# A change to a kernel

A Trainium2 kernel in Tile. Each change is traced through the code before it is run; then its result is given, and at the end why.

## The inputs

From the reference program:

~~~python
D_MODEL = 1024
BATCH = 1
SEQ = 1024
DEPTH = 1
D_MIX = 2 * D_MODEL
CONV_W = D_MIX // 4
CONV_K = 31
RET_W = D_MIX // 4
RET_HEADS = 4
RET_HD = RET_W // RET_HEADS
RET_CHUNK = 128
MLA_W = D_MIX // 2
MLA_HEADS = 8
MLA_V_HD = MLA_W // MLA_HEADS
MLA_NOPE = 128
MLA_ROPE = 64
MLA_Q_RANK = 384
MLA_KV_RANK = 256
ATTN_BLOCK = 128
ROPE_BASE = 10000.0
EPS = 1e-6
OFF_RET = 2 * CONV_W
OFF_QLAT = OFF_RET + 3 * RET_W
OFF_KVLAT = OFF_QLAT + MLA_Q_RANK
OFF_KROPE = OFF_KVLAT + MLA_KV_RANK
OFF_GATE = OFF_KROPE + MLA_ROPE
N_IN = OFF_GATE + D_MIX
SPLIT_POINTS = (OFF_RET, OFF_QLAT, OFF_KVLAT, OFF_KROPE, OFF_GATE)
kernel_name = "hybrid_conv_retention_mla_encoder"
_drawn_inputs = setup_inputs
def setup_inputs(seed: int = 0) -> dict:
    key = jax.random.key(seed)
    ks = jax.random.split(key, 16)
    f32 = jnp.float32
    nrm = lambda k, shape, s: jax.random.normal(k, shape, f32) * s
    base_logit = jnp.log(2.0 ** (5.0 + jnp.arange(RET_HEADS, dtype=f32)) - 1.0)
    return {
        "x": nrm(ks[0], (BATCH, SEQ, D_MODEL), 1.0),
        "norm_g": 1.0 + nrm(ks[1], (DEPTH, D_MODEL), 0.02),
        "w_in": nrm(ks[2], (DEPTH, D_MODEL, N_IN), D_MODEL ** -0.5),
        "conv_dw_w": nrm(ks[3], (DEPTH, CONV_K, CONV_W), CONV_K ** -0.5),
        "conv_dw_b": nrm(ks[4], (DEPTH, CONV_W), 0.02),
        "conv_ln_g": 1.0 + nrm(ks[5], (DEPTH, CONV_W), 0.02),
        "conv_ln_b": nrm(ks[6], (DEPTH, CONV_W), 0.02),
        "ret_decay_logit": base_logit[None, None, :] + nrm(ks[7], (DEPTH, 2, RET_HEADS), 0.1),
        "mla_qa_g": 1.0 + nrm(ks[8], (DEPTH, MLA_Q_RANK), 0.02),
        "mla_w_uq": nrm(ks[9], (DEPTH, MLA_Q_RANK, MLA_HEADS * (MLA_NOPE + MLA_ROPE)), MLA_Q_RANK ** -0.5),
        "mla_kva_g": 1.0 + nrm(ks[10], (DEPTH, MLA_KV_RANK), 0.02),
        "mla_w_ukv": nrm(ks[11], (DEPTH, MLA_KV_RANK, MLA_HEADS * (MLA_NOPE + MLA_V_HD)), MLA_KV_RANK ** -0.5),
        "w_out": nrm(ks[12], (DEPTH, D_MIX, D_MODEL), D_MIX ** -0.5),
        "final_g": 1.0 + nrm(ks[13], (D_MODEL,), 0.02),
    }
def setup_inputs(seed=0):
    import zlib
    import numpy as np
    out = dict(_drawn_inputs(seed))
    spreads = {}
    factors = {'norm_g': 4.117,
     'conv_dw_b': 8.0,
     'conv_ln_g': 8.0,
     'conv_ln_b': 8.0,
     'mla_qa_g': 8.0,
     'mla_kva_g': 8.0,
     'final_g': 2.739}
    for name, (base, spread) in spreads.items():
        noise = np.random.default_rng([zlib.crc32(name.encode()), seed]).standard_normal(out[name].shape)
        drawn = base * np.exp(spread * noise) if base else spread * noise
        out[name] = __import__('jax').numpy.asarray(drawn.astype(out[name].dtype))
    for name, factor in factors.items():
        out[name] = (out[name] * factor).astype(out[name].dtype)
    return out
~~~

## The kernel

This version passes the check below. Parts that the changes do not touch are left out, as marked.

~~~python
from contextlib import ExitStack
import numpy as np
import concourse.bass as bass
import concourse.tile as tile
from concourse import bass_isa, mybir
F32 = mybir.dt.float32
F32R = mybir.dt.float32r
AF = mybir.ActivationFunctionType
ALU = mybir.AluOpType
AX = mybir.AxisListType
ADD, SUB, MUL, MAX = ALU.add, ALU.subtract, ALU.mult, ALU.max
P = 128
S = 1024
D = 1024
KT = D // P
HS = 512
CONV_K = 31
HALO = CONV_K // 2
NC_CONV = 4
RH = 4
C = 128
NCH = S // C
MH = 8
QT = 3
KVT = 2
NG = 16
EPS = 1e-6
KSCALE = 128.0 ** -0.5
SM_SCALE = 192.0 ** -0.5
UW = 256
NU = 21
PV_F32 = (0, 2, 4, 6)
S_BUFS = 18
P_BUFS = 2
NWA = 5
NYA = 5
LTB = 3
PRO = ["up", "up", "pv", "qk", "qk", "pp"]
LATP = [(i, h) for i in range(5) for h in range(2)]
MAIN2 = ["pp", "pp"]
BG2 = ["qk", "up", "qk", "up", "qk", "pv"]
T18, T19 = 8, 8
XN = [4, 1, 1, 1, 1, 1, 1, 1]
LASTC = [(0, 0, HS), (1, 0, 256), (1, 256, HS)]
POOL_SPLIT = range(4, 11)
V_G, V_CW, V_CB, V_LG, V_LB, V_QG, V_KG = 0, 8, 132, 136, 140, 144, 147
NV = 149
def body(tc, xT, x, w_in, w_uqn, w_uqr, w_uk, w_uv, w_out, vecs, decay, final_g,
         t_ret, t_mla, t_idx, t_iota, idm, out):
    nc = tc.nc
    act, dve, pool, pe, sp = nc.scalar, nc.vector, nc.gpsimd, nc.tensor, nc.sync
    def stt(eng, o, a, s, b, op0, op1):
        eng.scalar_tensor_tensor(o, a, s, b, op0=op0, op1=op1)
    def tt(eng, o, a, b, op):
        eng.tensor_tensor(o, a, b, op=op)
    def split_l(eng, lo, src, hi, scale=1.0):
        stt(eng, lo, src, scale, hi.bitcast(F32), MUL, SUB)
    root = ExitStack()
    const = root.enter_context(tc.tile_pool(name="const", bufs=1, side="left"))
    psp = root.enter_context(tc.tile_pool(name="psum", bufs=1, space=bass.MemoryType.PSUM))
    PSB = {"qk": 3, "pp": 2, "pv": 1, "up": 2}
    cnt = [0]
    def ps(tag):
        cnt[0] += 1
        return psp.tile([P, HS], F32, name=f"ps{cnt[0]}", tag=tag, bufs=PSB[tag])
    MAIN = ["qk", "pp", "qk", "pp", "qk"]
    BG = ["up", "up", "pv"]
    rr = {"m": 0, "b": 0}
    def ps_main():
        rr["m"] += 1
        return ps(MAIN[rr["m"] % len(MAIN)])
    def ps_bg():
        rr["b"] += 1
        return ps(BG[rr["b"] % len(BG)])
    def mk(pl, shape, dt=F32, tag=None, bufs=None):
        cnt[0] += 1
        kw = {} if bufs is None else {"bufs": bufs}
        return pl.tile(shape, dt, name=f"{tag}{cnt[0]}", tag=tag, **kw)
    r_dram = tc.dram_tile([S], F32, name="r_dram")
    g_dram = [tc.dram_tile([P, S], F32, name=f"g_dram{i}") for i in range(NG)]
    y_dram = [tc.dram_tile([P, S], F32, name=f"y_dram{i}") for i in range(NG)]
    l_dram = [tc.dram_tile([P, S], F32, name=f"l_dram{i}") for i in range(QT + KVT + 1)]
    vec = mk(const, [P, NV], tag="vec")
# ... lines 84 to 86 left out
    cwh = mk(const, [P, NC_CONV * CONV_K], tag="cwh")
    def rsqrt_col(o, a, scale, eps):
        pool.tensor_scalar(o, a, scale, eps, op0=MUL, op1=ADD)
        n = o.shape[-1]
        pool.tensor_tensor(o, o, eps_c[:, :n], op=ALU.pow)
    p1x = ExitStack()
    p1 = p1x.enter_context(tc.tile_pool(name="p1", bufs=1, side="left"))
    xH = [mk(p1, [P, S], F32R, tag=f"xH{k}") for k in range(KT)]
    xL = [mk(p1, [P, S], F32R, tag=f"xL{k}") for k in range(KT)]
    rbc = mk(p1, [P, S], tag="rbc")
    w_v = w_in.rearrange("(k p) c -> p k c", p=P)
    r0x = ExitStack()
    r0 = r0x.enter_context(tc.tile_pool(name="r0", bufs=1, side="right"))
    cvx = ExitStack()
    cv = cvx.enter_context(tc.tile_pool(name="cv", bufs=1, side="right"))
    ssx = mk(cv, [P, S], tag="cm")
    def load_x(k, n):
        tf = mk(cv, [P, S + 2 * HALO], tag="hp", bufs=4)[:, :S]
        g = vec[:, V_G + k:V_G + k + 1]
        for i in range(n):
            c = slice(i * S // n, (i + 1) * S // n)
            sp.dma_start(tf[:, c], xT[k * P:(k + 1) * P, c])
            if k == 0 and i == 0:
                pool.dma_start(vec, vecs)
                w0[0][2](0, 1)
            act.activation(xH[k][:, c], tf[:, c], AF.Identity, scale=g)
            split_l(dve, xL[k][:, c], tf[:, c], xH[k][:, c], g)
        xraw.append(tf)
    def sq_x(k):
        tf = xraw[k]
        if k == 0:
            act.activation(ssx, tf, AF.Square)
        else:
            act.activation(tf, tf, AF.Square)
            tt(pool, ssx, ssx, tf, ADD)
    xraw = []
    def load_w(u, g, steps=()):
        hi = mk(p1, [P, 4, UW], F32R, tag="wh", bufs=4)
        lo = mk(p1, [P, 4, UW], F32R, tag="wl", bufs=4)
        t = mk(p1, [P, 4, UW], tag="wraw", bufs=2)
        def piece(a, b):
            sp.dma_start(t[:, a:b], w_v[:, g * 4 + a:g * 4 + b, u * UW:(u + 1) * UW])
            act.copy(hi[:, a:b], t[:, a:b])
            split_l(dve, lo[:, a:b], t[:, a:b], hi[:, a:b])
        if steps is None:
            return hi, lo, piece
        sp.dma_start(t, w_v[:, g * 4:g * 4 + 4, u * UW:(u + 1) * UW])
        act.copy(hi, t)
        if u in POOL_SPLIT:
            tt(pool, lo, t, hi.bitcast(F32), SUB)
        else:
            split_l(dve, lo, t, hi)
        return hi, lo
    def load_unit(u):
        pr = [load_w(u, 0), load_w(u, 1)]
        return [(pr[k // 4][0][:, k % 4, :], pr[k // 4][1][:, k % 4, :]) for k in range(KT)]
    def mm3(o, sh, sl, mh, ml, first, last, skip=False):
        pe.matmul(o, sh, mh, start=first, stop=False, skip_group_check=skip)
        pe.matmul(o, sh, ml, start=False, stop=False, skip_group_check=skip)
        pe.matmul(o, sl, mh, start=False, stop=last, skip_group_check=skip)
    a_half = {}
    def ev_conv(ci, hp):
        def ev(t, h, o):
            hs = slice(h * HS, (h + 1) * HS)
            if t == 0:
                a = mk(cv, [P, HS], tag="ca", bufs=4)
                dve.tensor_tensor(a, o, rbc[:, hs], op=MUL)
                a_half[ci, h] = a
            else:
                b = mk(cv, [P, HS], tag="cb", bufs=2)
                dve.tensor_tensor(b, o, rbc[:, hs], op=MUL)
                act.activation(b, b, AF.Tanh, scale=0.5)
                stt(dve, hp[:, HALO + h * HS:HALO + (h + 1) * HS], b, 1.0, a_half[ci, h], ADD, MUL)
        return ev
    def ev_gate(gi):
        def ev(t, h, o):
            hs = slice(h * HS, (h + 1) * HS)
            a = mk(p1, [P, HS], tag="ga", bufs=2)
            dve.tensor_tensor(a, o, rbc[:, hs], op=MUL)
            act.activation(a, a, AF.Silu)
            sp.dma_start(g_dram[gi + t][:, hs], a)
        return ev
    gpool = [p1, "ga", 2]
    def ev_gate_t(gi):
        def ev(t, h, o):
            hs = slice(h * HS, (h + 1) * HS)
            a = mk(gpool[0], [P, HS], tag=gpool[1], bufs=gpool[2])
            gpool[:] = gpool[3:] + gpool[:3]
            stt(dve, a, o, 0.5, rbc[:, hs], MUL, MUL)
            act.activation(o, a, AF.Tanh)
            stt(dve, a, o, 1.0, a, ADD, MUL)
            sp.dma_start(g_dram[gi + t][:, hs], a)
        return ev
    bg = []
    def tick(n):
        while n > 0 and bg:
            g = bg.pop(0)
            try:
                next(g)
                n -= 1
                if g in rrobin:
                    bg.append(g)
                else:
                    bg.insert(0, g)
            except StopIteration:
                pass
    rrobin = []
    def drain():
        tick(1 << 30)
    def run_unit(u, w, ev, nxt, per, hook=None):
        res = None
        for t in range(2):
            for h in range(2):
                o = ps(first8.pop(0)) if first8 else ps_main()
                for k in range(KT):
                    if rrobin:
                        tick((k + 1) * per // KT - k * per // KT)
                    wh, wl = w[k]
                    mm3(o, wh[:, t * P:(t + 1) * P], wl[:, t * P:(t + 1) * P],
                        xH[k][:, h * HS:(h + 1) * HS], xL[k][:, h * HS:(h + 1) * HS],
                        k == 0, k == KT - 1)
                if t == 0 and h == 0 and nxt < NU:
                    res = load_unit(nxt)
                ev(t, h, o)
                if not rrobin:
                    tick(per)
                if hook is not None and t == 0 and h == 0:
                    hook()
        return res
# ... lines 216 to 240 left out
    for i in range(NC_CONV):
# ... lines 242 to 245 left out
        accs.append(mk(cv, [P, S], tag="acc", bufs=4))
    def row_rsqrt(ss, scale, eps, o, d):
        col = mk(const, [P, KT], tag="rrc", bufs=2)
        sp.dma_start(col, ss[0:1, :].rearrange("o (p n) -> o p n", n=KT))
        rsqrt_col(col, col, scale, eps)
        sp.dma_start(d.rearrange("(p n) -> p n", n=KT), col)
        if o is not None:
            sp.dma_start(o, d.rearrange("(o s) -> o s", o=1).to_broadcast([P, S]))
    def allsum(t):
        for h in range(2):
            pool.partition_all_reduce(t[:, h * HS:(h + 1) * HS], t[:, h * HS:(h + 1) * HS], P, bass_isa.ReduceOp.add)
# ... lines 257 to 266 left out
    act.activation(e1, e1, AF.Exp, scale=-1.0)
# ... lines 268 to 271 left out
    NT = 9
# ... lines 273 to 282 left out
    def conv_gen(ci):
        hp, acc = hps[ci], accs[ci]
        wv = cwh[:, ci * CONV_K:(ci + 1) * CONV_K]
        dve.tensor_scalar(acc, hp[:, 0:S], wv[:, 0:1], vec[:, V_CB + ci:V_CB + ci + 1], op0=MUL, op1=ADD)
        yield
        for j in range(1, CONV_K):
            stt(dve, acc, hp[:, j:j + S], wv[:, j:j + 1], acc, MUL, ADD)
            yield
        if ci > 0:
            tt(dve, cm, accs[0] if ci == 1 else cm, acc, ADD)
            yield
# ... lines 294 to 359 left out
    for ss, n, d in ((lss, 384.0, lq_dram), (lsk, 256.0, lk_dram)):
        allsum(ss)
        row_rsqrt(ss, 1.0 / n, EPS, None, d)
    def trig(pl, tag):
        c, s_ = mk(pl, [P, S], tag=tag, bufs=2), mk(pl, [P, S], tag=tag, bufs=2)
        sp.dma_start(c, t_ret[0])
        sp.dma_start(s_, t_ret[1])
        tt(pool, c, c, rbc, MUL)
        tt(pool, s_, s_, rbc, MUL)
        return c, s_
    def ev_rope(dst, tr, tmp):
        cosr, sinr = tr
        def ev(t, h, o):
            hs = slice(h * HS, (h + 1) * HS)
            a, b = tmp()
            dve.tensor_tensor(a, o, cosr[:, hs], op=MUL)
            dve.tensor_tensor(b[0:64], o[64:128], sinr[64:128, hs], op=MUL)
            dve.tensor_tensor(b[64:128], o[0:64], sinr[0:64, hs], op=MUL)
            tt(pool, dst[:, t, hs], a, b, ADD)
        return ev
    def run_v(u, w, nxt, vN, per):
        res = None
        for sp2 in range(4):
            o = ps_main()
            for j in range(2):
                st = 2 * sp2 + j
                for k in range(KT):
                    kk_ = j * KT + k
                    if rrobin:
                        tick((kk_ + 1) * per // 16 - kk_ * per // 16)
                    mm3(o[:, j * UW:(j + 1) * UW], xH[k][:, st * P:(st + 1) * P], xL[k][:, st * P:(st + 1) * P],
                        w[k][0], w[k][1], k == 0, k == KT - 1)
            if sp2 == 0 and nxt < NU:
                res = load_unit(nxt)
            for j in range(2):
                st = 2 * sp2 + j
                act.activation(vN[:, st, :], o[:, j * UW:(j + 1) * UW], AF.Identity, scale=rcol[:, st:st + 1])
            if not rrobin:
                tick(per)
        return res
    kT, qT, vN = [None, None], [None, None], [None, None]
    kT[0], qT[0] = mk(r0, [P, 2, S], tag="k0"), mk(r0, [P, 2, S], tag="q0")
    vN[0] = mk(r0, [P, NCH, UW], tag="v0")
# ... lines 403 to 408 left out
    drain()
    cvx.close()
    rtx = ExitStack()
    rt = rtx.enter_context(tc.tile_pool(name="rt", bufs=1, reuse_waits="tile", side="right"))
    kT[1], qT[1] = mk(rt, [P, 2, S], tag="k1"), mk(rt, [P, 2, S], tag="q1")
# ... lines 414 to 417 left out
    def w2():
        return mk(rt, [P, HS], tag="w2", bufs=10)
# ... lines 420 to 426 left out
    gC = mk(rt, [P, 8], tag="gC")
    act.activation(gC, lg, AF.Exp, scale=float(C))
    dve.tensor_scalar(kd[:, 0:4], lg[:, 0:4], iot[:, 1, 1:2], None, op0=MUL)
    dve.tensor_scalar(kd[:, 4:8], lg[:, 4:8], iot[:, 1, 0:1], None, op0=MUL)
    act.activation(kd, kd, AF.Exp)
    dve.tensor_scalar(kd, kd, KSCALE, None, op0=MUL)
    for h in range(RH):
        dve.tensor_scalar(Dm[:, h, :], idx[:, 0, :], lg[:, h:h + 1], None, op0=MUL)
        stt(dve, Dm[:, h, :], idx[:, 1, :], lg[:, 4 + h:5 + h], Dm[:, h, :], MUL, ADD)
        act.activation(Dm[:, h, :], Dm[:, h, :], AF.Exp)
        dve.tensor_scalar(Dm[:, h, :], Dm[:, h, :], KSCALE, None, op0=MUL)
        act.activation(qd[:, h, 0, :], iot[:, 0, :], AF.Exp, scale=lg[:, h:h + 1])
        dve.tensor_scalar(qd[:, h, 1, :], iot[:, 0, :], -1.0, float(C + 1), op0=MUL, op1=ADD)
        act.activation(qd[:, h, 1, :], qd[:, h, 1, :], AF.Exp, scale=lg[:, 4 + h:5 + h])
    def ret_gen(h):
        kTh, qTh = kT[h // 2][:, h % 2, :], qT[h // 2][:, h % 2, :]
        vh = vN[h // 2][:, :, (h % 2) * P:(h % 2 + 1) * P]
        Sf, Sb = [mk(rt, [P, NCH, P], tag=t, bufs=n) for t, n in ((("b4", 2),) * 2 if h == 3 else (("Sf", 1), ("Sb", 1)))]
        for hf in range(2):
            o = ps_bg()
# ... lines 447 to 449 left out
            kn = w2()
            act.copy(kn, o)
            yield
            for pr in range(2):
                vd = w2()
                v4 = vd.rearrange("p (n t e) -> p n t e", n=2, t=2)
                n0 = 4 * hf + 2 * pr
                act.activation(v4[:, :, 0, :], vh[:, n0:n0 + 2, :], AF.Identity, scale=kd[:, h:h + 1])
                act.activation(v4[:, :, 1, :], vh[:, n0:n0 + 2, :], AF.Identity, scale=kd[:, 4 + h:5 + h])
                yield
                o = ps_bg()
                for j in range(2):
                    a, b = (P if n0 + j == NCH - 1 else 0), (P if n0 + j == 0 else 256)
                    pe.matmul(o[:, j * 256 + a:j * 256 + b], kn[:, (2 * pr + j) * P:(2 * pr + j + 1) * P],
                              vd[:, j * 256 + a:j * 256 + b], start=True, stop=True)
                yield
                for j in range(2):
# ... lines 467 to 469 left out
                    elif n < NCH - 1:
                        stt(dve, Sf[:, n + 1, :], Sf[:, n, :], gC[:, h:h + 1], o[:, j * 256:j * 256 + P], MUL, ADD)
                    if n > 0:
                        dve.tensor_copy(Sb[:, n - 1, :], o[:, j * 256 + P:(j + 1) * 256])
                yield
        for n in range(NCH - 2, 0, -1):
            stt(dve, Sb[:, n - 1, :], Sb[:, n, :], gC[:, 4 + h:5 + h], Sb[:, n - 1, :], MUL, ADD)
        yield
        for hf in range(2):
            hs = slice(hf * HS, (hf + 1) * HS)
            qf, qb = w2(), w2()
            for dst, i in ((qf, 0), (qb, 1)):
                tt(pool, dst.rearrange("p (n i) -> p n i", i=P), qTh[:, hs].rearrange("p (n i) -> p n i", i=P),
                   qd[:, h, i:i + 1, :].to_broadcast([P, 4, P]), MUL)
            o = ps_bg()
# ... lines 485 to 494 left out
            for j in range(4):
                n = 4 * hf + j
                js = slice(j * P, (j + 1) * P)
                pe.matmul(o[:, js], sm[:, js], vh[:, n, :], start=True, stop=False)
                if n > 0:
# ... lines 500 to 505 left out
            va = mk(rt, [P, 4], tag="va", bufs=2)
            dve.tensor_reduce(mu, o3, axis=AX.X, op=ADD)
            d = w2()
            d3 = d.rearrange("p (n e) -> p n e", e=P)
            stt(dve, d3, mu.rearrange("p (n o) -> p n o", o=1).to_broadcast([P, 4, P]), -1.0 / P, o3, MUL, ADD)
            yield
            sq = w2()
            act.activation(sq, d, AF.Square)
            dve.tensor_reduce(va, sq.rearrange("p (n e) -> p n e", e=P), axis=AX.X, op=ADD)
            rsqrt_col(va, va, 1.0 / P, EPS)
            yield
            for j in range(4):
                act.activation(d3[:, j, :], d3[:, j, :], AF.Identity, scale=va[:, j:j + 1])
            o = ps_bg()
            for j in range(4):
# ... lines 521 to 527 left out
    tmp1 = lambda: (w2(), w2())
    bg.append(ret_gen(0))
    bg.append(ret_gen(1))
    rrobin.append(None)
    MAIN[:] = MAIN2
    BG[:] = BG2
    wn = run_unit(15, wn, ev_rope(kT[1], tr1, tmp1), 16, 5)
    wn = run_unit(16, wn, ev_rope(qT[1], tr1, tmp1), 17, 5)
    wn = run_v(17, wn, 18, vN[1], 5)
    rrobin += [ret_gen(2), ret_gen(3)]
    bg += rrobin[1:]
    wn = run_unit(18, wn, ev_gate_t(10), 19, T18)
    wn = run_unit(19, wn, ev_gate_t(12), 20, T19)
    def hook():
        drain()
        rtx.close()
        r0x.close()
        fin = root.enter_context(tc.tile_pool(name="fin", bufs=1, reuse_waits="tile", side="right"))
        la = latx.enter_context(tc.tile_pool(name="la", bufs=1, reuse_waits="tile", side="right"))
        wt = wtx.enter_context(tc.tile_pool(name="wt", bufs=1, reuse_waits="tile", side="right"))
        late.extend([fin, la, wt])
        gpool[:] = [wt, "xr", 1, wt, "xs", 1]
    late, latx, wtx = [], ExitStack(), ExitStack()
    wn = run_unit(20, wn, ev_gate_t(14), 21, 14, hook)
    fin, la, wt = late
    lH = [mk(la, [P, S], F32R, tag=f"lH{i}") for i in range(5)]
    lL = [mk(la, [P, S], F32R, tag=f"lL{i}") for i in range(5)]
    cosm = mk(wt, [P, S], tag="cosm")
    sinm = mk(wt, [P, S], tag="sinm")
    def wload(src, n, w, tag):
        r = mk(wt, [P, HS], tag="wr", bufs=2)[:, :n * w].rearrange("p (n w) -> p n w", n=n)
        hi = mk(wt, [P, n, w], F32R, tag="wh" + tag)
        lo = mk(wt, [P, n, w], F32R, tag="wl" + tag)
        sp.dma_start(r, src.rearrange("(k p) c -> p k c", p=P))
        act.copy(hi, r)
        split_l(dve, lo, r, hi)
        return hi, lo
    def lw_k(h):
        return wload(w_uk[:, h * P:(h + 1) * P], KVT, P, "k")
    def lw_q(h):
        return wload(w_uqn[:, h * P:(h + 1) * P], QT, P, "q")
    def lw_r(p):
        return wload(w_uqr[:, p * P:(p + 1) * P], QT, P, "r")
    def lw_v(p):
        return wload(w_uv[:, p * 256:(p + 1) * 256], KVT, 256, "v")
    W = {("k", 0): lw_k(0), ("v", 0): lw_v(0)}
# ... lines 574 to 576 left out
    W["q", 0] = lw_q(0)
    def half(i):
        return slice(i * HS, (i + 1) * HS)
    def row_bc(pl, tag, d, h):
        t = mk(pl, [P, HS], tag=tag)
        sp.dma_start(t, d[half(h)].rearrange("(o s) -> o s", o=1).to_broadcast([P, HS]))
        return t
    krt, rows = [], {}
    def lat_rows(h):
        rows[1, h] = row_bc(fin, "rb", lk_dram, h)
        rows[0, h] = row_bc(wt, "xh", lq_dram, h)
    def lat(i, h):
        pl, tag, n = LT.pop(0)
        LT.append((pl, tag, n))
        t = mk(pl, [P, HS], tag=tag, bufs=n)
        sp.dma_start(t, l_dram[i][:, half(h)])
        g = vec[:, V_QG + i:V_QG + i + 1]
        tt(pool if (i, h) in LATP else dve, t, t, rows[int(i >= QT), h], MUL)
        act.activation(lH[i][:, half(h)], t, AF.Identity, scale=g)
        split_l(dve, lL[i][:, half(h)], t, lH[i][:, half(h)], g)
    LT = [(wt, "lt", LTB)] * LTB + [(fin, "osb", 2), (fin, "g", 2)] * 2
    lat_rows(0)
    lat(3, 0)
    lat(4, 0)
    for h in range(2):
        t, tk = mk(fin, [P, HS], tag="sum", bufs=2), mk(fin, [P, HS], tag="g" if h else "osb", bufs=2)
        sp.dma_start(t, l_dram[5][:, half(h)])
        sp.dma_start(tk, t_mla[2][:, half(h)])
        tt(pool, t, t, tk, MUL)
        krt.append(t)
    for i in range(QT):
        lat(i, 0)
    p1x.close()
    atx = ExitStack()
    at = atx.enter_context(tc.tile_pool(name="at", bufs=1, reuse_waits="tile", side="left"))
    K2 = mk(at, [P, S], F32R, tag="K2")
    K3 = mk(at, [P, S], F32R, tag="K3")
    kk, qq, q2, vv = {}, {}, {}, {}
    PRO_ = list(PRO)
    def sc(tag, bufs, dt=F32):
        return mk(at, [P, HS], dt, tag=tag, bufs=bufs)
    def g_kr():
        for h in range(2):
            o = ps_up()
            pe.matmul(o, i2, krt[h], start=True, stop=True)
            act.copy(K2[0:64, half(h)], o[0:64])
            act.copy(K3[64:128, half(h)], o[64:128])
            split_l(dve, K2[64:128, half(h)], o[64:128], K3[64:128, half(h)])
            split_l(dve, K3[0:64, half(h)], o[0:64], K2[0:64, half(h)])
    def ps_up():
        return ps(PRO_.pop(0) if PRO_ else "up")
    def up3(w, lat, n, hf):
        o = ps_up()
        for k in range(n):
            mm3(o, w[0][:, k, :], w[1][:, k, :], lH[lat + k][:, half(hf)], lL[lat + k][:, half(hf)], k == 0, k == n - 1)
        return o
    def g_k(h, hf):
        o = up3(W["k", h], QT, KVT, hf)
        hi, lo = sc("kH", 3, F32R), sc("kL", 3, F32R)
        act.copy(hi, o)
        split_l(dve, lo, o, hi)
        kk[h, hf] = hi, lo
    def g_q(h, hf):
        o = up3(W["q", h], 0, QT, hf)
        hi, lo = sc("qH", 3, F32R), sc("qL", 3, F32R)
        act.copy(hi, o)
        split_l(dve, lo, o, hi)
        qq[h, hf] = hi, lo
    rst = {}
    def g_r(p, hf):
        o = up3(W["r", p], 0, QT, hf)
        xr = mk(wt, [P, HS], tag="xr")
        xs = mk(wt, [P, HS], tag="xs")
        act.copy(xr, o)
        for q in range(4):
            s0 = (q ^ 1) * 32
            sp.dma_start(xs[q * 32:(q + 1) * 32], xr[s0:s0 + 32])
        rst[p, hf] = xr, xs
    def g_r2(p, hf):
        xr, xs = rst.pop((p, hf))
        tt(pool, xr, xr, cosm[:, half(hf)], MUL)
        tt(pool, xs, xs, sinm[:, half(hf)], MUL)
        tt(pool, xr, xr, xs, ADD)
        xh = mk(wt, [P, HS], F32R, tag="xh")
        act.copy(xh, xr)
        a, b = sc("QA", 3, F32R), sc("QB", 3, F32R)
        split_l(dve, a[0:64], xr[0:64], xh[0:64])
        split_l(dve, b[0:64], xr[64:128], xh[64:128])
        act.copy(a[64:128], xh[0:64].bitcast(F32))
        act.copy(b[64:128], xh[64:128].bitcast(F32))
        q2[2 * p, hf], q2[2 * p + 1, hf] = a, b
    def g_v(p, i):
        wh, wl = W["v", p]
        o = ps_up()
        for j in range(2):
            st = 2 * i + j
            for k in range(KVT):
                ss = slice(st * P, (st + 1) * P)
                mm3(o[:, j * 256:(j + 1) * 256], lH[QT + k][:, ss], lL[QT + k][:, ss], wh[:, k, :], wl[:, k, :],
                    k == 0, k == KVT - 1)
        for j in range(2):
            kt = 2 * i + j
            oj = o[:, j * 256:(j + 1) * 256]
            if kt in PV_F32:
                f = mk(at, [P, 256], tag="vF", bufs=len(PV_F32) + 2)
                act.copy(f, oj)
                vv[p, kt] = f
            else:
                hi = mk(at, [P, 256], F32R, tag="vH", bufs=10 - len(PV_F32))
                lo = mk(at, [P, 256], F32R, tag="vL", bufs=10 - len(PV_F32))
                act.copy(hi, oj)
                split_l(dve, lo, oj, hi)
                vv[p, kt] = hi, lo
    class Unit:
        def __init__(self, u):
            self.h, self.qh = u // 2, u % 2
            self.S = []
            self.M = None
        def qk(self, kt):
            h, qh = self.h, self.qh
            kh, kl = kk[h, kt // 4]
            qh_, ql_ = qq[h, qh]
            Q2 = q2[h, qh]
            ks = slice((kt % 4) * P, (kt % 4 + 1) * P)
            kg = slice(kt * P, (kt + 1) * P)
            o = ps("qk")
            pe.matmul(o, kh[:, ks], qh_, start=True, stop=False)
            pe.matmul(o, kh[:, ks], ql_, start=False, stop=False)
            pe.matmul(o, kl[:, ks], qh_, start=False, stop=False)
            pe.matmul(o, K2[:, kg], Q2, start=False, stop=False)
            pe.matmul(o, K3[:, kg], Q2, start=False, stop=True)
            s = sc("S", S_BUFS)
            act.copy(s, o)
            self.S.append(s)
            if kt == 1:
                self.M = sc("M", 2)
                tt(dve, self.M, o, self.S[0], MAX)
            elif kt > 1:
                tt(dve, self.M, o, self.M, MAX)
        def mx(self):
            self.mb = sc("mb", 2)
            pool.partition_all_reduce(self.mb, self.M, P, bass_isa.ReduceOp.max)
            self.sum, self.acc = None, mk(fin, [P, HS], tag="sum", bufs=2)
            self.g = mk(fin, [P, HS], tag="g", bufs=2)
            sp.dma_start(self.g, g_dram[8 + self.h][:, half(self.qh)])
        def pvs(self, kt):
            if kt == 0:
                self.pv = ps("pv")
            p, c = self.h // 2, (self.h % 2) * P
            s = self.S[kt]
            tt(pool, s, s, self.mb, SUB)
            if kt in PV_F32:
                act.activation(s, s, AF.Exp, scale=SM_SCALE)
                if kt == 0:
                    self.sum = s
                else:
                    tt(dve, self.acc, s, self.sum, ADD)
                    self.sum = self.acc
                pe.matmul(self.pv, vv[p, kt][:, c:c + P], s, start=(kt == 0), stop=(kt == 7))
                return
            o = ps("pp")
            act.activation(o, s, AF.Exp, scale=SM_SCALE)
            ph = sc("PH", P_BUFS, F32R)
            pl = sc("PL", P_BUFS, F32R)
            act.copy(ph, o)
            split_l(dve, pl, o, ph)
            tt(dve, self.acc, o, self.sum, ADD)
            self.sum = self.acc
            vh, vl = vv[p, kt]
            mm3(self.pv, vh[:, c:c + P], vl[:, c:c + P], ph, pl, kt == 0, kt == 7)
        def fin_a(self):
            self.o = mk(fin, [P, HS], tag="osb", bufs=2)
            tt(dve, self.o, self.pv, self.g, MUL)
        def fin_s(self):
            i = self.h * 2 + self.qh
            o = ps("pp")
            for j in range(4):
                pe.transpose(o[:, j * P:(j + 1) * P], self.sum.rearrange("p (q f) -> p f q", f=4)[:, j, :], ident)
            col = mk(fin, [P, 4], tag="col", bufs=2)
            dve.tensor_reduce(col, o.rearrange("p (f k) -> p f k", f=4), axis=AX.X, op=ADD)
            dve.reciprocal(col, col)
            d = tc.dram_tile([HS], F32, name=f"rs_dram{i}")
            sp.dma_start(d.rearrange("(p n) -> p n", n=4), col)
            self.rb = mk(fin, [P, HS], tag="rb", bufs=1)
            sp.dma_start(self.rb, d.rearrange("(o s) -> o s", o=1).to_broadcast([P, HS]))
        def fin_b(self):
            tt(pool, self.o, self.o, self.rb, MUL)
            sp.dma_start(y_dram[8 + self.h][:, half(self.qh)], self.o)
    g_k(0, 0)
    lat_rows(1)
    lat(3, 1)
    lat(4, 1)
    g_v(0, 0)
    g_k(0, 1)
    g_r(0, 0)
    for i in range(QT):
        lat(i, 1)
    g_q(0, 0)
    g_kr()
    g_r2(0, 0)
    g_r(0, 1)
    g_r2(0, 1)
    def slot_plan(u):
        p, r = u // 4, u % 4
        a, b = 2 * p, 2 * p + 1
        last = p == MH // 2 - 1
        if r == 0:
            return {0: [lambda: W.update({("k", b): lw_k(b)}), lambda: g_q(a, 1)],
                    2: [lambda: g_v(p, 1)], 4: [lambda: g_v(p, 2)],
                    5: [lambda: W.update({("q", b): lw_q(b)})],
                    6: [lambda: g_v(p, 3)]}
        if r == 1:
            d = {0: [lambda: g_k(b, 0)], 2: [lambda: g_q(b, 0)], 5: [lambda: g_k(b, 1)]}
            if not last:
                d[1] = [lambda: W.update({("r", p + 1): lw_r(p + 1)})]
                d[3] = [lambda: g_r(p + 1, 0)]
                d[6] = [lambda: g_r2(p + 1, 0)]
                d[7] = [lambda: W.update({("v", p + 1): lw_v(p + 1)})]
            return d
        if r == 2:
            d = {1: [lambda: g_q(b, 1)]}
            if not last:
                d[0] = [lambda: W.update({("k", a + 2): lw_k(a + 2)})]
                d[3] = [lambda: g_k(a + 2, 0)]
                d[4] = [lambda: W.update({("q", a + 2): lw_q(a + 2)})]
                d[6] = [lambda: g_v(p + 1, 0)]
            return d
        if last:
            return {}
        return {0: [lambda: g_r(p + 1, 1)], 2: [lambda: g_q(a + 2, 0)], 3: [lambda: g_r2(p + 1, 1)],
                5: [lambda: g_k(a + 2, 1)]}
    fg_y = {}
    NUN = 2 * MH
    prev = old = None
    for u in range(NUN + 1):
        cur = Unit(u) if u < NUN else None
        plan = slot_plan(u) if cur else {}
        if u == NUN - 1:
            wtx.close()
            latx.close()
            pax = ExitStack()
            pa = pax.enter_context(tc.tile_pool(name="pa", bufs=1, reuse_waits="tile", side="right"))
            woH = [mk(pa, [P, D], F32R, tag=f"woH{k}") for k in range(NWA)]
            woL = [mk(pa, [P, D], F32R, tag=f"woL{k}") for k in range(NWA)]
            rp = [pa, 1, 1]
            def wo_load(k):
                t = mk(rp[0], [P, D], tag="wor", bufs=rp[1])
                sp.dma_start(t, w_out[k * P:(k + 1) * P, :])
                act.copy(woH[k], t)
                split_l(dve, woL[k], t, woH[k])
            def y_load(hf, k):
                if rp[0] is not pa and k % 2:
                    t = mk(fin, [P, HS], tag="g", bufs=2)
                else:
                    t = mk(rp[0], [P, HS], tag="yr", bufs=rp[2])
                pool_ = pa if k % 8 < NYA else rp[0]
                hi = mk(pool_, [P, HS], F32R, tag=f"yh{k % 8}")
                lo = mk(pool_, [P, HS], F32R, tag=f"yl{k % 8}")
                sp.dma_start(t, y_dram[k][:, half(hf)])
                act.copy(hi, t)
                split_l(dve, lo, t, hi)
                fg_y[hf, k] = hi, lo
            plan = {1 + k: [lambda k=k: wo_load(k), lambda k=k: y_load(0, k)] for k in range(NWA)}
        for kt in range(8):
            if cur:
                cur.qk(kt)
            if prev:
                prev.pvs(kt)
            if cur and kt == 7:
                cur.mx()
            if old and kt == 1:
                old.fin_s()
            if old and kt == 6:
                old.fin_b()
            for f in plan.get(kt, []):
                f()
        if prev:
            prev.fin_a()
        old, prev = prev, cur
    SB = [("qk", "qk"), ("up", "up"), ("qk", "pv"), ("pp", "pp")]
    ob = [[ps(a) for a in SB[i]] for i in range(2)]
    def wo_mm(st, k, c, a=0, b=HS):
        yh, yl = fg_y[st // 4, k]
        ss = slice((st % 4) * P, (st % 4 + 1) * P)
        cs = slice(c * HS + a, c * HS + b)
        mm3(ob[st % 4][c][:, a:b], yh[:, ss], yl[:, ss], woH[k][:, cs], woL[k][:, cs], k == 0, k == NG - 1, st == 7)
    for k in range(NWA):
        for st in range(2):
            for c in range(2):
                wo_mm(st, k, c)
    old.fin_s()
    atx.close()
    pb = root.enter_context(tc.tile_pool(name="pb", bufs=1, reuse_waits="tile", side="left"))
    rp[:] = [pb, 2, 2]
    woH += [mk(pb, [P, D], F32R, tag=f"woH{k}") for k in range(NWA, NG)]
    woL += [mk(pb, [P, D], F32R, tag=f"woL{k}") for k in range(NWA, NG)]
    fg = mk(pb, [P, D], tag="fg")
    for k in range(NWA, 8):
        wo_load(k)
        y_load(0, k)
    old.fin_b()
    ob += [[ps(a) for a in SB[i]] for i in range(2, 4)]
    for k in range(NWA):
        for st in range(2, 4):
            for c in range(2):
                wo_mm(st, k, c)
    for k in range(NWA, 8):
        for st in range(4):
            for c in range(2):
                wo_mm(st, k, c)
        wo_load(k + 3)
        y_load(0, k + 3)
    for k in range(11, NG):
        wo_load(k)
        y_load(0, k)
    sp.dma_start(fg, final_g.to_broadcast([P, D]))
    def finish(st):
        z = mk(pb, [P, D], tag="z", bufs=2)
        sp.dma_start(z, x[st * P:(st + 1) * P, :])
        s2 = mk(pb, [P, 4], tag="s2", bufs=2)
        s1 = mk(pb, [P, 2], tag="s1", bufs=2)
        o2 = ob[st % 4]
        ch = [(0, 0, HS), (1, 0, HS)] if st < 7 else LASTC
        for i, (c, a, b) in enumerate(ch):
            for k in range(8, NG):
                wo_mm(st, k, c, a, b)
            zc = z[:, c * HS + a:c * HS + b]
            tt(dve, zc, o2[c][:, a:b], zc, ADD)
            sq = mk(fin, [P, HS], tag="osb", bufs=2)[:, :b - a]
            act.activation(sq, zc, AF.Square, accum_out=s2[:, i:i + 1])
            tt(dve, zc, zc, fg[:, c * HS + a:c * HS + b], MUL)
            if 0 < i < len(ch) - 1:
                tt(pool, s2[:, i:i + 1], s2[:, i - 1:i], s2[:, i:i + 1], ADD)
            if i == len(ch) - 2:
                pool.tensor_scalar(s1[:, 0:1], s2[:, i:i + 1], 1.0 / D, EPS, op0=MUL, op1=ADD)
        i = len(ch) - 1
        stt(dve, s1[:, 1:2], s2[:, i:i + 1], 1.0 / D, s1[:, 0:1], MUL, ADD)
        pool.tensor_tensor(s1[:, 1:2], s1[:, 1:2], eps_c[:, :1], op=ALU.pow)
        for c in range(2):
            if c == 0:
                act.activation(z[:, half(c)], z[:, half(c)], AF.Identity, scale=s1[:, 1:2])
            else:
                dve.tensor_scalar(z[:, half(c)], z[:, half(c)], s1[:, 1:2], None, op0=MUL)
            sp.dma_start(out[st * P:(st + 1) * P, half(c)], z[:, half(c)])
    for st in range(4):
        finish(st)
    for k in range(8):
        y_load(1, k)
    for st in range(4, 8):
        ob[st % 4] = [ps(a) for a in SB[st % 4]]
        for c in range(2):
            for k in range(8):
                wo_mm(st, k, c)
        if st == 7:
            for k in range(8, NG):
                y_load(1, k)
    for st in range(4, 8):
        finish(st)
    pax.close()
    root.close()
def _tables():
    f = np.float32
    pos = np.arange(S, dtype=f)
    def cs(dim):
        inv = (f(1.0) / (f(10000.0) ** (np.arange(0, dim, 2, dtype=f) / f(dim)))).astype(f)
        ang = (pos[:, None] * inv[None, :]).astype(f)
        ang = np.concatenate([ang, ang], axis=-1)
        return np.cos(ang).astype(f), np.sin(ang).astype(f)
    c, s = cs(128)
    sgn = np.where(np.arange(128) < 64, 1.0, -1.0).astype(f)
    t_ret = np.stack([c.T, (s * sgn).T])
    c, s = cs(64)
    sg = np.where(np.arange(64) < 32, -1.0, 1.0).astype(f)
    ss = s * sg
    t_mla = np.stack([np.concatenate([c, c], 1).T, np.concatenate([ss, ss], 1).T, np.concatenate([c, ss], 1).T])
    i = np.arange(128, dtype=f)
    t_idx = np.stack([np.maximum(i[None, :] - i[:, None], 0), np.maximum(i[:, None] - i[None, :], 0)], axis=1)
    t_iota = np.zeros((128, 2, 128), f)
    t_iota[:, 0, :] = i[None, :] + 1
    t_iota[:, 1, 0] = i
    t_iota[:, 1, 1] = 127 - i
    eye = np.eye(128, dtype=f)
    e2 = np.tile(np.eye(64, dtype=f), (2, 2))
# ... lines 960 to 978 left out
    def pt(v):
        return np.ascontiguousarray(v.reshape(-1, 128).T)
# ... lines 981 to 995 left out
def kernel(**inputs):
# ... lines 997 to 1001 left out
    for name, v in arrays.items():
        feeds[f"in_{name}_dram"] = v
        args[name] = nc.dram_tensor(f"in_{name}_dram", v.shape, mybir.dt.from_np(v.dtype), kind="ExternalInput").ap()
    o = nc.dram_tensor("out_0_dram", (S, D), F32, kind="ExternalOutput").ap()
    with tile.TileContext(nc, schedule_with_timeline_sim=True) as tc:
        body(tc, out=o, **args)
    r = _run(nc, [feeds], core_ids=[0])
    return r.results[0]["out_0_dram"].reshape(1, S, D)
~~~

## The check

Each version is built for the chip and then run in the instruction-level simulator with its race detector on. The run must end, and the outputs must be finite and agree with the reference within bounds. A version can fail by a data race, a semaphore race, a deadlock, NaN or inf, wrong values, a read of memory that it has not written, or a refusal by the build. The simulator fills memory that was never written with NaN and refuses most reads of bytes that still belong to an earlier tile. Tile gives a tile its slot at its first write; tiles of one tag take their slots in the order in which the code first writes them, while other ready work may be reordered; a deadlock over slots is found when the kernel is built.

## Change 1, to the kernel above

~~~diff
--- before.py
+++ after.py
@@ -29,9 +29,11 @@
 SM_SCALE = 192.0 ** -0.5
 UW = 256
 NU = 21
-PV_F32 = (0, 2, 4, 6)
-S_BUFS = 18
-P_BUFS = 2
+PV_F32 = ((), (), (), (4,))
+VF_BUFS, VH_BUFS = 1, 10
+S_BUFS, SX_BUFS = 14, 3
+Q_BUFS = 2
+P_BUFS = 4
 NWA = 5
 NYA = 5
 LTB = 3
@@ -41,7 +43,7 @@
 BG2 = ["qk", "up", "qk", "up", "qk", "pv"]
 T18, T19 = 8, 8
 XN = [4, 1, 1, 1, 1, 1, 1, 1]
-LASTC = [(0, 0, HS), (1, 0, 256), (1, 256, HS)]
+LASTC = [(0, 0, 256), (1, 0, HS), (0, 256, HS)]
 POOL_SPLIT = range(4, 11)
 V_G, V_CW, V_CB, V_LG, V_LB, V_QG, V_KG = 0, 8, 132, 136, 140, 144, 147
 NV = 149
@@ -546,10 +548,12 @@
         la = latx.enter_context(tc.tile_pool(name="la", bufs=1, reuse_waits="tile", side="right"))
         wt = wtx.enter_context(tc.tile_pool(name="wt", bufs=1, reuse_waits="tile", side="right"))
         late.extend([fin, la, wt])
+        lx = lxx.enter_context(tc.tile_pool(name="lx", bufs=1, reuse_waits="tile", side="right"))
+        late.append(lx)
         gpool[:] = [wt, "xr", 1, wt, "xs", 1]
-    late, latx, wtx = [], ExitStack(), ExitStack()
+    late, latx, wtx, lxx = [], ExitStack(), ExitStack(), ExitStack()
     wn = run_unit(20, wn, ev_gate_t(14), 21, 14, hook)
-    fin, la, wt = late
+    fin, la, wt, lx = late
     lH = [mk(la, [P, S], F32R, tag=f"lH{i}") for i in range(5)]
     lL = [mk(la, [P, S], F32R, tag=f"lL{i}") for i in range(5)]
     cosm = mk(wt, [P, S], tag="cosm")
@@ -594,7 +598,7 @@
         tt(pool if (i, h) in LATP else dve, t, t, rows[int(i >= QT), h], MUL)
         act.activation(lH[i][:, half(h)], t, AF.Identity, scale=g)
         split_l(dve, lL[i][:, half(h)], t, lH[i][:, half(h)], g)
-    LT = [(wt, "lt", LTB)] * LTB + [(fin, "osb", 2), (fin, "g", 2)] * 2
+    LT = [(lx, "lt", LTB)] * LTB + [(fin, "osb", 2), (fin, "g", 2)] * 2
     lat_rows(0)
     lat(3, 0)
     lat(4, 0)
@@ -638,7 +642,7 @@
         kk[h, hf] = hi, lo
     def g_q(h, hf):
         o = up3(W["q", h], 0, QT, hf)
-        hi, lo = sc("qH", 3, F32R), sc("qL", 3, F32R)
+        hi, lo = sc("qH", Q_BUFS, F32R), sc("qL", Q_BUFS, F32R)
         act.copy(hi, o)
         split_l(dve, lo, o, hi)
         qq[h, hf] = hi, lo
@@ -677,13 +681,13 @@
         for j in range(2):
             kt = 2 * i + j
             oj = o[:, j * 256:(j + 1) * 256]
-            if kt in PV_F32:
-                f = mk(at, [P, 256], tag="vF", bufs=len(PV_F32) + 2)
+            if kt in PV_F32[p]:
+                f = mk(at, [P, 256], tag="vF", bufs=VF_BUFS)
                 act.copy(f, oj)
                 vv[p, kt] = f
             else:
-                hi = mk(at, [P, 256], F32R, tag="vH", bufs=10 - len(PV_F32))
-                lo = mk(at, [P, 256], F32R, tag="vL", bufs=10 - len(PV_F32))
+                hi = mk(at, [P, 256], F32R, tag="vH", bufs=VH_BUFS)
+                lo = mk(at, [P, 256], F32R, tag="vL", bufs=VH_BUFS)
                 act.copy(hi, oj)
                 split_l(dve, lo, oj, hi)
                 vv[p, kt] = hi, lo
@@ -699,13 +703,13 @@
             Q2 = q2[h, qh]
             ks = slice((kt % 4) * P, (kt % 4 + 1) * P)
             kg = slice(kt * P, (kt + 1) * P)
-            o = ps("qk")
+            o = ps_main()
             pe.matmul(o, kh[:, ks], qh_, start=True, stop=False)
             pe.matmul(o, kh[:, ks], ql_, start=False, stop=False)
             pe.matmul(o, kl[:, ks], qh_, start=False, stop=False)
             pe.matmul(o, K2[:, kg], Q2, start=False, stop=False)
             pe.matmul(o, K3[:, kg], Q2, start=False, stop=True)
-            s = sc("S", S_BUFS)
+            s = s_tile()
             act.copy(s, o)
             self.S.append(s)
             if kt == 1:
@@ -725,7 +729,7 @@
             p, c = self.h // 2, (self.h % 2) * P
             s = self.S[kt]
             tt(pool, s, s, self.mb, SUB)
-            if kt in PV_F32:
+            if kt in PV_F32[p]:
                 act.activation(s, s, AF.Exp, scale=SM_SCALE)
                 if kt == 0:
                     self.sum = s
@@ -734,14 +738,16 @@
                     self.sum = self.acc
                 pe.matmul(self.pv, vv[p, kt][:, c:c + P], s, start=(kt == 0), stop=(kt == 7))
                 return
-            o = ps("pp")
-            act.activation(o, s, AF.Exp, scale=SM_SCALE)
             ph = sc("PH", P_BUFS, F32R)
             pl = sc("PL", P_BUFS, F32R)
-            act.copy(ph, o)
-            split_l(dve, pl, o, ph)
-            tt(dve, self.acc, o, self.sum, ADD)
-            self.sum = self.acc
+            act.activation(ph, s, AF.Exp, scale=SM_SCALE)
+            act.activation(s, s, AF.Exp, scale=SM_SCALE)
+            split_l(dve, pl, s, ph)
+            if kt == 0:
+                self.sum = s
+            else:
+                tt(dve, self.acc, s, self.sum, ADD)
+                self.sum = self.acc
             vh, vl = vv[p, kt]
             mm3(self.pv, vh[:, c:c + P], vl[:, c:c + P], ph, pl, kt == 0, kt == 7)
         def fin_a(self):
@@ -749,7 +755,7 @@
             tt(dve, self.o, self.pv, self.g, MUL)
         def fin_s(self):
             i = self.h * 2 + self.qh
-            o = ps("pp")
+            o = ps("up")
             for j in range(4):
                 pe.transpose(o[:, j * P:(j + 1) * P], self.sum.rearrange("p (q f) -> p f q", f=4)[:, j, :], ident)
             col = mk(fin, [P, 4], tag="col", bufs=2)
@@ -762,6 +768,7 @@
         def fin_b(self):
             tt(pool, self.o, self.o, self.rb, MUL)
             sp.dma_start(y_dram[8 + self.h][:, half(self.qh)], self.o)
+    MAIN[:] = ["qk", "pp", "qk", "pp", "qk"]
     g_k(0, 0)
     lat_rows(1)
     lat(3, 1)
@@ -776,6 +783,19 @@
     g_r2(0, 0)
     g_r(0, 1)
     g_r2(0, 1)
+    lxx.close()
+    sxx = ExitStack()
+    sx = sxx.enter_context(tc.tile_pool(name="sx", bufs=1, reuse_waits="tile", side="right"))
+    S_ROT = [(at, S_BUFS)] * S_BUFS
+    for i in range(SX_BUFS):
+        S_ROT.insert((i + 1) * S_BUFS // SX_BUFS + i, (sx, SX_BUFS))
+    s_next = [0]
+    def s_tile():
+        if s_next[0] is None:
+            return sc("S", S_BUFS)
+        pl, n = S_ROT[s_next[0] % len(S_ROT)]
+        s_next[0] += 1
+        return mk(pl, [P, HS], tag="S", bufs=n)
     def slot_plan(u):
         p, r = u // 4, u % 4
         a, b = 2 * p, 2 * p + 1
@@ -811,7 +831,10 @@
     for u in range(NUN + 1):
         cur = Unit(u) if u < NUN else None
         plan = slot_plan(u) if cur else {}
+        if u == NUN - 2:
+            s_next[0] = None
         if u == NUN - 1:
+            sxx.close()
             wtx.close()
             latx.close()
             pax = ExitStack()
@@ -904,7 +927,8 @@
             tt(dve, zc, o2[c][:, a:b], zc, ADD)
             sq = mk(fin, [P, HS], tag="osb", bufs=2)[:, :b - a]
             act.activation(sq, zc, AF.Square, accum_out=s2[:, i:i + 1])
-            tt(dve, zc, zc, fg[:, c * HS + a:c * HS + b], MUL)
+            zf = o2[c][:, a:b] if st == 7 else zc
+            tt(dve, zf, zc, fg[:, c * HS + a:c * HS + b], MUL)
             if 0 < i < len(ch) - 1:
                 tt(pool, s2[:, i:i + 1], s2[:, i - 1:i], s2[:, i:i + 1], ADD)
             if i == len(ch) - 2:
@@ -913,10 +937,11 @@
         stt(dve, s1[:, 1:2], s2[:, i:i + 1], 1.0 / D, s1[:, 0:1], MUL, ADD)
         pool.tensor_tensor(s1[:, 1:2], s1[:, 1:2], eps_c[:, :1], op=ALU.pow)
         for c in range(2):
+            zf = o2[c] if st == 7 else z[:, half(c)]
             if c == 0:
-                act.activation(z[:, half(c)], z[:, half(c)], AF.Identity, scale=s1[:, 1:2])
+                act.activation(z[:, half(c)], zf, AF.Identity, scale=s1[:, 1:2])
             else:
-                dve.tensor_scalar(z[:, half(c)], z[:, half(c)], s1[:, 1:2], None, op0=MUL)
+                dve.tensor_scalar(z[:, half(c)], zf, s1[:, 1:2], None, op0=MUL)
             sp.dma_start(out[st * P:(st + 1) * P, half(c)], z[:, half(c)])
     for st in range(4):
         finish(st)
~~~

### Trace

1. The hunks in order.
- Constants: `PV_F32` becomes one tuple per pair. `VF_BUFS, VH_BUFS = 1, 10`, `S_BUFS, SX_BUFS = 14, 3`, `Q_BUFS = 2`, `P_BUFS = 4`.
- - `LASTC` becomes (0,0:256), (1,0:512), (0,256:512).
- A pool `lx` opens above `wt`; `LT` takes its "lt" tiles from it.
- `g_q` uses 2 slots for "qH" and "qL". `g_v` tests `PV_F32[p]`.
- `qk` takes its bank by `ps_main()` and its S tile by `s_tile()`.
- `pvs` writes Exp to `ph` and again to `s`, in SBUF, with no "pp" bank.
- `fin_s` takes an "up" bank.
- `MAIN` is reset. `lxx` closes, `sx` opens, and a rotation over 17 slots is built. It stops at u = 14, and `sx` closes at u = 15.
- `finish` for st 7 keeps the product with `fg` in PSUM.

2. Space. In `at`, vF/vH/vL go from 18 KiB to 21, S loses 8, qH/qL lose 4, PH/PL gain 8: the net is -1 KiB. On the right, `wt` loses three 2 KiB "lt" slots, `lx` holds the same 6 KiB, and `sx` later holds 3 x 2 KiB. No growth.

3. Pool order. The right side stacks fin, la, wt, lx. `lxx.close()` pops the top after the last `lat(i, 1)`, and then sx stands on wt. At u = 15 the closes are sx, wt, la. `late` gets four entries before the four-name unpacking, and `lxx` is bound before `run_unit(20, ...)` calls the hook.

4. `S_ROT`: inserts at 4, 10 and 16 of a list growing from 14 to 17, so 14 at-entries and 3 sx-entries. Could S run out? At `qk(kt)` the previous unit holds 8 - kt tiles and the current one kt + 1, so 9, plus S[0] held as `self.sum` until kt 1. Ten is below 14. From u = 14 every tile is in `at`. Unit 13's sx tiles are last read by pvs in u = 14, before `sxx.close()` at u = 15.

5. q slots. `g_q(a,0)` comes before its unit and `g_q(a,1)` at u = 4p, kt 0. `g_q(b,0)` at u = 4p+1, kt 2 takes the slot of (a,0), whose last qk was in u = 4p. `g_q(b,1)` at u = 4p+2, kt 1 takes that of (a,1), finished in u = 4p+1. `g_q(a+2,0)` at u = 4p+3, kt 2 follows unit 4p+2's last read. Two slots suffice.

6. v slots. Tile n reuses tile n-10. `g_v(p+1, 0)` at u = 4p+2, kt 6 takes the ninth and tenth slots. `g_v(p+1, 1)` at u = 4p+4, kt 2 needs the old kt 0 and 1; `prev.pvs(0)` and `prev.pvs(1)` of unit 4p+3 stand earlier. At kt 4 it needs the old 2 and 3, at kt 6 the old 4 and 5. For p = 3, kt 4 goes to the single vF tile and seven pairs remain, indices 24 to 30, reusing 14 to 20. Each old reader stands before the write.

7. The new Exp pair. `act.activation(ph, s, ...)` reads s before `act.activation(s, s, ...)` overwrites it, both on ScalarE with the dependence tracked. `split_l(dve, pl, s, ph)` then gives exp minus its rounded part. At kt 0 `self.sum = s`; at kt 1 `acc = s1 + s0`. In unit 12 to 15, kt 4 goes the fp32 way with `vv[3, 4]` a single tile, matching `PV_F32[3] = (4,)` in both functions. Every operand starts at partition 0.

8. `acc` has tag "sum" with 2 slots. Unit u's acc is first written in loop u+1 at kt 1 and read by `fin_s` in loop u+2 at kt 1. Two are live at once at most.

9. PSUM in the main loop: scores rotate over 3 qk and 2 pp banks, `ps_up` and `fin_s` share 2 up banks, and pv has 1. Each up tile is evacuated by instructions beside it. PSB is unchanged at 8 banks.

10. `finish(7)`. The order is chunk (0,0:256), (1,0:512), (0,256:512). i = 1 satisfies both `0 < i < 2` and `i == len(ch) - 2`, so s2[1] becomes the two-chunk sum and feeds s1[0]; i = 2 adds the rest. Does VectorE's product in `o2[0][:, 0:256]` disturb the matmuls that later add into columns 256:512? Those have `start=False`, since k is 8 to 15, so nothing clears bits. By the Trainium skill's PSUM page, VectorE writes change no has_written bit. The columns are disjoint. The write is fp32, with both inputs `zc` and `fg` in SBUF, which is legal. The final reads `o2[0]` and `o2[1]` cover 1024 columns, all written by the three products. Same-bank accesses of PE, DVE and ACT are ordered by the framework's bank tracking.

11. The tail of `fin_s`. `ob` for i = 0, 1 takes ("qk","qk") and ("up","up"), and the first `wo_mm` loop writes them. Then `old.fin_s()` asks for a third "up" tile with 2 slots. Previously it asked for "pp", free at that point. Does this close a cycle? The tile waits for `ob[1][0]`, last read by `tt(dve, zc, o2[c]...)` in `finish(1)`, which is later in the code.

12. What does `finish(1)` need? It needs `wo_mm(1, k, 0)` for k 0 to 15. The `woH` of k >= 5 lie in `pb`, over the closed `at`. `fin_s` reads `self.sum`, a `fin` tile, and `ident`, so `at` is released without it. yh0 of k = 8 waits for `wo_mm(2..3, 0)`, whose banks are the third qk slot, the pv bank that `fin_a` freed, and the two idle pp banks. No up bank is involved.

13. The "osb" tag has 2 slots. Unit 15's `self.o` holds one until the delayed `fin_b`; unit 14's was released by its own `fin_b`. The squares in `finish(0)` and `finish(1)` can pass one after another through the other slot, as slots are handed out from a free pool. "g" is free after `fin_a`. "col" and "rb" serve `fin_s` alone here.

14. DRAM. The delayed `fin_b` writes `y_dram[15][:, half(1)]`; `y_load(0, 15)` reads `half(0)`, written by unit 14's `fin_b` in loop 16. The columns are disjoint, so the data form no cycle. A tracker that took the two strided halves as overlapping would add an edge from `fin_b` to `y_load(0, 15)` and close one; the Trainium skill does not say how fine this is. `y_load(1, 15)` stands after `finish(1)`, so the late write reaches it.

15. Afterwards, st 5 asks for two more up tiles. One takes `ob[1][1]`'s slot and the other the slot `fin_s` leaves after its reduce. `fin_s` needs no later up tile. The transposes have to be passed over by ready matmuls, which the scheduler permits.

16. Weighing. Slots for q, v, S and sum close, and the arithmetic keeps its values. The riskiest new access is the up bank in the last `fin_s`. It is delayed until `zc` of `finish(1)` has read `ob[1][0]`, and the disjoint `half(0)` read in `y_load(0, k)` keeps that free of a cycle. The forecast is a pass, with a slot deadlock as the main alternative.

Verdict before the run: it passes the check (chance of passing: 66 in 100).

### Result

The version passed the check.

## Why change 1 passed

A near version deadlocked:

~~~text
DeadlockException: Deadlock detected!
Tile yh01600_8626 (needed by I-8629, InstTensorCopy from kernel.py::836) is waiting for a slot of tag 'yh0' of pool 'pa' (bufs=1); all of that tag's slots are held by yh01568_8378.
Tile yr1611_8649 (needed by I-8652, InstDMACopy from kernel.py::835) is waiting for a slot of tag 'yr' of pool 'pb' (bufs=2); all of that tag's slots are held by yr1599_8625, yr1605_8637.
Tile g1614_8655 (needed by I-8658, InstDMACopy from kernel.py::835) is waiting for a slot of tag 'g' of pool 'fin' (bufs=2); all of that tag's slots are held by g1602_8631, g1608_8643.
[cut]
~~~

From that version to this one (the hunks that bear on the fault; 14 others are left out):

~~~diff
--- before.py
+++ after.py
@@ -42,5 +44,5 @@
 T18, T19 = 8, 8
 XN = [4, 1, 1, 1, 1, 1, 1, 1]
-LASTC = [(0, 0, HS), (1, 0, 256), (2, 0, 256)]
+LASTC = [(0, 0, 256), (1, 0, HS), (0, 256, HS)]
 POOL_SPLIT = range(4, 11)
 V_G, V_CW, V_CB, V_LG, V_LB, V_QG, V_KG = 0, 8, 132, 136, 140, 144, 147
@@ -859,6 +882,6 @@
         yh, yl = fg_y[st // 4, k]
         ss = slice((st % 4) * P, (st % 4 + 1) * P)
-        cs = slice(c * HS + a, c * HS + b) if c < 2 else slice(HS + 256 + a, HS + 256 + b)
-        mm3(ob[st % 4][c][:, a:b], yh[:, ss], yl[:, ss], woH[k][:, cs], woL[k][:, cs], k == 0, k == NG - 1)
+        cs = slice(c * HS + a, c * HS + b)
+        mm3(ob[st % 4][c][:, a:b], yh[:, ss], yl[:, ss], woH[k][:, cs], woL[k][:, cs], k == 0, k == NG - 1, st == 7)
     for k in range(NWA):
         for st in range(2):
@@ -899,14 +922,12 @@
         ch = [(0, 0, HS), (1, 0, HS)] if st < 7 else LASTC
         for i, (c, a, b) in enumerate(ch):
-            if c == 2:
-                o2.append(ps(SB[0][0]))
-            for k in range(0 if c == 2 else 8, NG):
+            for k in range(8, NG):
                 wo_mm(st, k, c, a, b)
-            zs = slice(c * HS + a, c * HS + b) if c < 2 else slice(HS + 256 + a, HS + 256 + b)
-            zc = z[:, zs]
+            zc = z[:, c * HS + a:c * HS + b]
             tt(dve, zc, o2[c][:, a:b], zc, ADD)
             sq = mk(fin, [P, HS], tag="osb", bufs=2)[:, :b - a]
             act.activation(sq, zc, AF.Square, accum_out=s2[:, i:i + 1])
-            tt(dve, zc, zc, fg[:, zs], MUL)
+            zf = o2[c][:, a:b] if st == 7 else zc
+            tt(dve, zf, zc, fg[:, c * HS + a:c * HS + b], MUL)
             if 0 < i < len(ch) - 1:
                 tt(pool, s2[:, i:i + 1], s2[:, i - 1:i], s2[:, i:i + 1], ADD)
@@ -928,7 +950,7 @@
     for st in range(4, 8):
         ob[st % 4] = [ps(a) for a in SB[st % 4]]
-        for c, a, b in (LASTC[:2] if st == 7 else [(0, 0, HS), (1, 0, HS)]):
+        for c in range(2):
             for k in range(8):
-                wo_mm(st, k, c, a, b)
+                wo_mm(st, k, c)
         if st == 7:
             for k in range(8, NG):
~~~

The easiest place to break is the late reuse of the y tiles. `hi = mk(pool_, [P, HS], F32R, tag=f"yh{k % 8}")` has one slot, so `y_load(1, 8)` waits until every reader of `fg_y[1, 0]` is done. Here those readers are `for k in range(8): wo_mm(st, k, c)` for st 4 to 7. All stand before `y_load(1, 8)`, and `finish` starts at `for k in range(8, NG)`.

In the near version `LASTC` had a chunk `(2, 0, 256)`. Its products for k 0 to 7 ran in `finish(7)` through `range(0 if c == 2 else 8, NG)`, into a bank from `o2.append(ps(SB[0][0]))`. The three "qk" banks belong to st 4 and 6 and are freed only by their `finish`, which needs y tiles 8 to 15. Those wait for tiles 0 to 7, still owed to `finish(7)`: a cycle.

The message fits. From `yh01568` to `yh01600` is 32 names: 24 for eight loads and 8 for the `ob` banks. So they are `fg_y[1, 0]` and `fg_y[1, 8]`. The "yr" waiter (k = 12) and the "g" waiter (k = 13) queue behind it.

The message shows the slot still held by the earlier tile; that a slot frees only after its tile's last reader is inferred from it, since the check's slot statement tells only when a slot is taken.

On a chip. No chip run of this version is shown, and a pass in the simulator leaves that open.

The trace in hindsight. Step 10 comes nearest to what decides: k is 8 to 15 in `finish`, and all of `LASTC` stays in two banks. Yet no step followed `fg_y[1, 0]` to `y_load(1, 8)`, the reuse that deadlocked in the near version. Steps 11 to 15 closed another slot risk, the third "up" tile in the last `fin_s`.

Step 13 on the free "osb" slot rests on scheduler behaviour that no printed line shows; step 15 on matmuls passing the transposes rests on the check's statement that other ready work may be reordered. The pass settles that no cycle arises there, nor from the two halves of `y_dram[15]` in step 14. Step 4 did not count "sx" apart. With ten live tiles and sx entries at positions 4, 10 and 16 of 17, at most two of its three slots are live.

To carry over. When the last output block is split into chunks, list for each single-buffered operand tile its last reader, and check that this reader needs no PSUM bank whose release depends on the tile that next takes the operand's slot.
